# A change to a kernel

A Trainium2 kernel in Tile. Each change is traced through the code before it is run; then its result is given, and at the end why.

## The reference

~~~python
import jax, jax.numpy as jnp
from jax import lax
import numpy as np
D_MODEL = 2048
BATCH = 1
SEQ = 256
DEPTH = 1
MEM_LEN = 256
MLA_HEADS = 8
Q_LORA = 512
KV_LORA = 512
QK_NOPE = 128
QK_ROPE = 64
V_HEAD = 128
ROPE_THETA = 10000.0
MLA_OUT = MLA_HEADS * V_HEAD
CONV_WIDTH = 1024
CONV_K = 3
X_HEADS = 4
X_HEAD_DIM = 256
X_WIDTH = X_HEADS * X_HEAD_DIM
D_FF = 5632
FFN_CONV_K = 3
N_BRANCH = 3
Q_BLOCK = 128
EPS = 1e-6
SPLITS = (Q_LORA, KV_LORA, QK_ROPE, CONV_WIDTH, CONV_WIDTH, CONV_WIDTH, X_WIDTH, N_BRANCH * D_MODEL)
IN_COLS = Q_LORA + KV_LORA + QK_ROPE + 3 * CONV_WIDTH + X_WIDTH + N_BRANCH * D_MODEL
kernel_name = "hybrid_mla_shortconv_memxattn_convffn_encoder"
def rmsnorm(x, g):
    xf = x.astype(jnp.float32)
    y = xf * lax.rsqrt(jnp.mean(xf * xf, axis=-1, keepdims=True) + EPS)
    return (y * g.astype(jnp.float32)).astype(x.dtype)
def rope_angles(positions):
    inv_freq = jnp.power(ROPE_THETA, -jnp.arange(0, QK_ROPE, 2, dtype=jnp.float32) / QK_ROPE)
    ang = positions.astype(jnp.float32)[..., None] * inv_freq
    return jnp.cos(ang), jnp.sin(ang)
def apply_rope(t, cos, sin):
    tf = t.astype(jnp.float32)
    t1, t2 = jnp.split(tf, 2, axis=-1)
    out = jnp.concatenate([t1 * cos - t2 * sin, t1 * sin + t2 * cos], axis=-1)
    return out.astype(t.dtype)
def dwconv_centred(u, w):
    C = u.shape[-1]
    K = w.shape[0]
    return lax.conv_general_dilated(
        u, w[:, None, :].astype(u.dtype), window_strides=(1,), padding=[(K // 2, K // 2)],
        dimension_numbers=("NWC", "WIO", "NWC"), feature_group_count=C)
def mla_attention(q_nope, q_rope, k_nope, k_rope, v):
    B, S, H, _ = q_nope.shape
    nb = S // Q_BLOCK
    scale = (QK_NOPE + QK_ROPE) ** -0.5
    def blocks(t):
        return jnp.swapaxes(t.reshape((B, nb, Q_BLOCK) + t.shape[2:]), 0, 1)
    def one_block(qs):
        qn, qr = qs
        s = (jnp.einsum("bqhd,bkhd->bhqk", qn, k_nope)
             + jnp.einsum("bqhr,bkr->bhqk", qr, k_rope))
        p = jax.nn.softmax(s.astype(jnp.float32) * scale, axis=-1).astype(v.dtype)
        return jnp.einsum("bhqk,bkhd->bqhd", p, v)
    o = lax.map(one_block, (blocks(q_nope), blocks(q_rope)))
    return jnp.swapaxes(o, 0, 1).reshape(B, S, H * V_HEAD)
def memory_attention(q, mem_n, w_mem_kv):
    B, S, _ = q.shape
    M = mem_n.shape[1]
    kv = (mem_n @ w_mem_kv).reshape(B, M, 2, X_HEADS, X_HEAD_DIM)
    k, v = kv[:, :, 0], kv[:, :, 1]
    qh = q.reshape(B, S, X_HEADS, X_HEAD_DIM)
    s = jnp.einsum("bshd,bmhd->bhsm", qh, k).astype(jnp.float32) * (X_HEAD_DIM ** -0.5)
    p = jax.nn.softmax(s, axis=-1).astype(v.dtype)
    return jnp.einsum("bhsm,bmhd->bshd", p, v).reshape(B, S, X_WIDTH)
def hybrid_layer(x, mem, cos, sin, mix_norm, w_in, q_norm, w_uq, kv_norm, w_ukv, w_o_mla,
                 conv_w, w_out_conv, mem_norm, w_mem_kv, w_o_mem, gate_bias, w_o,
                 ffn_norm, w_up, ffn_conv_w, w_down):
    B, S, D = x.shape
    h = rmsnorm(x, mix_norm)
    z = h @ w_in
    idx = np.cumsum(np.array(SPLITS))[:-1].tolist()
    c_q, c_kv, k_r, cv, cb, cc, q_x, g = jnp.split(z, idx, axis=-1)
    q = (rmsnorm(c_q, q_norm) @ w_uq).reshape(B, S, MLA_HEADS, QK_NOPE + QK_ROPE)
    q_nope, q_rope = q[..., :QK_NOPE], q[..., QK_NOPE:]
    q_rope = apply_rope(q_rope, cos[:, :, None, :], sin[:, :, None, :])
    kv = (rmsnorm(c_kv, kv_norm) @ w_ukv).reshape(B, S, MLA_HEADS, QK_NOPE + V_HEAD)
    k_nope, v = kv[..., :QK_NOPE], kv[..., QK_NOPE:]
    k_rope = apply_rope(k_r, cos, sin)
    y_mla = mla_attention(q_nope, q_rope, k_nope, k_rope, v) @ w_o_mla
    y_conv = (cb * dwconv_centred(cc * cv, conv_w)) @ w_out_conv
    y_mem = memory_attention(q_x, rmsnorm(mem, mem_norm), w_mem_kv) @ w_o_mem
    gates = jax.nn.sigmoid((g + gate_bias).astype(jnp.float32)).astype(x.dtype)
    gates = gates.reshape(B, S, N_BRANCH, D)
    merged = gates[:, :, 0] * y_mla + gates[:, :, 1] * y_conv + gates[:, :, 2] * y_mem
    x = x + merged @ w_o
    u = dwconv_centred(rmsnorm(x, ffn_norm) @ w_up, ffn_conv_w)
    a, b = jnp.split(u, 2, axis=-1)
    x = x + (jax.nn.silu(a) * b) @ w_down
    return x
def setup_inputs(seed: int = 0) -> dict:
    key = jax.random.key(seed)
    ks = jax.random.split(key, 24)
    L = DEPTH
    f32 = jnp.float32
    def nrm(k, shape, scale):
        return jax.random.normal(k, shape, f32) * scale
    def gain(k, shape):
        return 1.0 + 0.01 * jax.random.normal(k, shape, f32)
    return {
        "x": nrm(ks[0], (BATCH, SEQ, D_MODEL), 1.0),
        "mem": nrm(ks[1], (BATCH, MEM_LEN, D_MODEL), 1.0),
        "positions": jnp.broadcast_to(jnp.arange(SEQ, dtype=jnp.int32), (BATCH, SEQ)),
        "mix_norm": gain(ks[2], (L, D_MODEL)),
        "w_in": nrm(ks[3], (L, D_MODEL, IN_COLS), D_MODEL ** -0.5),
        "q_norm": gain(ks[4], (L, Q_LORA)),
        "w_uq": nrm(ks[5], (L, Q_LORA, MLA_HEADS * (QK_NOPE + QK_ROPE)), Q_LORA ** -0.5),
        "kv_norm": gain(ks[6], (L, KV_LORA)),
        "w_ukv": nrm(ks[7], (L, KV_LORA, MLA_HEADS * (QK_NOPE + V_HEAD)), KV_LORA ** -0.5),
        "w_o_mla": nrm(ks[8], (L, MLA_OUT, D_MODEL), MLA_OUT ** -0.5),
        "conv_w": nrm(ks[9], (L, CONV_K, CONV_WIDTH), CONV_K ** -0.5),
        "w_out_conv": nrm(ks[10], (L, CONV_WIDTH, D_MODEL), CONV_WIDTH ** -0.5),
        "mem_norm": gain(ks[11], (L, D_MODEL)),
        "w_mem_kv": nrm(ks[12], (L, D_MODEL, 2 * X_WIDTH), D_MODEL ** -0.5),
        "w_o_mem": nrm(ks[13], (L, X_WIDTH, D_MODEL), X_WIDTH ** -0.5),
        "gate_bias": nrm(ks[14], (L, N_BRANCH * D_MODEL), 0.01),
        "w_o": nrm(ks[15], (L, D_MODEL, D_MODEL), D_MODEL ** -0.5),
        "ffn_norm": gain(ks[16], (L, D_MODEL)),
        "w_up": nrm(ks[17], (L, D_MODEL, 2 * D_FF), D_MODEL ** -0.5),
        "ffn_conv_w": nrm(ks[18], (L, FFN_CONV_K, 2 * D_FF), FFN_CONV_K ** -0.5),
        "w_down": nrm(ks[19], (L, D_FF, D_MODEL), D_FF ** -0.5),
        "final_norm": gain(ks[20], (D_MODEL,)),
    }
def reference(x, mem, positions, mix_norm, w_in, q_norm, w_uq, kv_norm, w_ukv, w_o_mla,
              conv_w, w_out_conv, mem_norm, w_mem_kv, w_o_mem, gate_bias, w_o,
              ffn_norm, w_up, ffn_conv_w, w_down, final_norm):
    cos, sin = rope_angles(positions)
    for l in range(DEPTH):
        x = hybrid_layer(x, mem, cos, sin, mix_norm[l], w_in[l], q_norm[l], w_uq[l], kv_norm[l],
                         w_ukv[l], w_o_mla[l], conv_w[l], w_out_conv[l], mem_norm[l],
                         w_mem_kv[l], w_o_mem[l], gate_bias[l], w_o[l], ffn_norm[l], w_up[l],
                         ffn_conv_w[l], w_down[l])
    return rmsnorm(x, final_norm)
_drawn_inputs = setup_inputs
def setup_inputs(seed=0):
    import zlib
    import numpy as np
    out = dict(_drawn_inputs(seed))
    spreads = {}
    factors = {'mix_norm': 5.858,
     'q_norm': 64.0,
     'kv_norm': 64.0,
     'mem_norm': 64.0,
     'gate_bias': 33.803,
     'ffn_norm': 64.0,
     'final_norm': 32.94}
    for name, (base, spread) in spreads.items():
        noise = np.random.default_rng([zlib.crc32(name.encode()), seed]).standard_normal(out[name].shape)
        drawn = base * np.exp(spread * noise) if base else spread * noise
        out[name] = __import__('jax').numpy.asarray(drawn.astype(out[name].dtype))
    for name, factor in factors.items():
        out[name] = (out[name] * factor).astype(out[name].dtype)
    return out
~~~

## The kernel

This version passes the check below.

~~~python
import math
from contextlib import ExitStack
import numpy as np
import concourse.bass as bass
import concourse.tile as tile
from concourse import mybir
from concourse._compat import with_exitstack
from concourse.masks import make_identity
F32 = mybir.dt.float32
F32R = mybir.dt.float32r
I32 = mybir.dt.int32
AF = mybir.ActivationFunctionType
ALU = mybir.AluOpType
AX = mybir.AxisListType
PSUM = bass.MemoryType.PSUM
P = 128
D = 2048
T = 256
KC = D // P
QL = 512
HEADS = 8
NOPE = 128
ROPE = 64
VD = 128
CW = 1024
XH = 4
XD = 256
FF = 5632
NFF = FF // P
NG = 2
GF = NFF // NG
EPS = 1e-6
WB = 2048
COLS = {}
_n = 0
for _name, _w in (
    ("mix", KC), ("mem", KC), ("qn", 4), ("kvn", 4), ("ffn", KC), ("fin", KC),
    ("gb", 3 * KC), ("cw", 3 * 8), ("invf", 1), ("sign", 1),
):
    COLS[_name] = _n
    _n += _w
NCOLS = _n
def _parts(c, bits, n):
    out = []
    for _ in range(n - 1):
        m, e = math.frexp(c)
        part = math.ldexp(round(math.ldexp(m, bits)), e - bits)
        out.append(part)
        c -= part
    out.append(c)
    return [float(np.float32(x)) for x in out]
TWO_PI = 2.0 * math.pi
WAKE = 8
TAIL = 4
STEP = 4096.0
COARSE = _parts(TWO_PI * STEP, 7, 5)
FINE = _parts(TWO_PI, 11, 4)
MAGIC = 12582912.0
PI_IN = 3.1415925
@with_exitstack
def tile_kernel(ctx: ExitStack, tc: tile.TileContext, a, out):
    nc = tc.nc
    ctx.enter_context(nc.allow_low_precision(reason="float32r halves hold float32 exactly"))
    const = ctx.enter_context(tc.tile_pool(name="const", bufs=1))
    raws = ctx.enter_context(tc.tile_pool(name="raws", bufs=3))
    his = ctx.enter_context(tc.tile_pool(name="his", bufs=3))
    los = ctx.enter_context(tc.tile_pool(name="los", bufs=2))
    slots = ctx.enter_context(tc.tile_pool(name="slots", bufs=54))
    tmp = ctx.enter_context(tc.tile_pool(name="tmp", bufs=2))
    tiny = ctx.enter_context(tc.tile_pool(name="tiny", bufs=2))
    mmps = ctx.enter_context(tc.tile_pool(name="mmps", bufs=5, space=PSUM))
    atps = ctx.enter_context(tc.tile_pool(name="atps", bufs=3, space=PSUM))
    def f32(ap):
        return ap.bitcast(F32)
    def slot(name, dtype=F32):
        return slots.tile([P, 2 * T], dtype, tag="slot", name=name)
    def half(t, i):
        return t[:, i * T : (i + 1) * T]
    def temp(name):
        tag, bufs = {"hl": ("hl", 2), "t": ("t", 3), "s": ("s", 2), "sq": ("sq", 3)}.get(name, ("w", 8))
        return tmp.tile([P, T], F32, tag=tag, name=name, bufs=bufs)
    cols = const.tile([P, NCOLS], F32, name="cols")
    nc.scalar.dma_start(cols, a["cols"])
    taps = const.tile([P, 6 * NFF], F32, name="taps")
    def col(name, i=0):
        if name == "fcw":
            return taps[:, i : i + 1]
        c = COLS[name] + i
        return cols[:, c : c + 1]
    ident = const.tile([P, P], F32, name="ident")
    make_identity(nc, ident)
    ones = const.tile([P, P], F32, name="ones")
    nc.gpsimd.memset(ones, 1.0)
    mhalf = const.tile([P, 2], F32, name="mhalf")
    nc.gpsimd.memset(mhalf, -0.5)
    def load(src, n=WB, pieces=1):
        raw = raws.tile([P, WB], F32, tag="raw", name="raw")
        w = n // pieces
        for i in range(pieces):
            s = slice(i * w, (i + 1) * w)
            nc.sync.dma_start(raw[:, s], src[:, s])
            yield raw
    def halves(raw, n=WB, pieces=1):
        hi = his.tile([P, WB], F32R, tag="hi", name="hi")
        lo = los.tile([P, WB], F32R, tag="lo", name="lo")
        w = n // pieces
        for i in range(pieces):
            s = slice(i * w, (i + 1) * w)
            nc.scalar.activation(hi[:, s], raw[:, s], AF.Copy)
            nc.vector.tensor_tensor(lo[:, s], raw[:, s], f32(hi[:, s]), op=ALU.subtract)
        return hi, lo
    def block(src, n=WB):
        return halves(next(load(src, n)), n)
    def psum(pool=mmps, tag="mm"):
        return pool.tile([P, 2 * T], F32, tag=tag, name="ps")
    def mm(hi, lo, off, xs):
        ps = psum()
        acc(ps, hi, lo, off, xs, True, True)
        return ps
    def acc(ps, hi, lo, off, xs, first, final):
        n = len(xs)
        for k, x in enumerate(xs):
            s = slice(off + k * P, off + (k + 1) * P)
            start, stop = first and k == 0, final and k == n - 1
            if stop:
                nc.tensor.matmul(ps[:, 0:T], lo[:, s], x[:, 0:T], start=False, stop=False)
                nc.tensor.matmul(ps, hi[:, s], x, start=start, stop=True)
            else:
                nc.tensor.matmul(ps, hi[:, s], x, start=start, stop=False)
                nc.tensor.matmul(ps[:, 0:T], lo[:, s], x[:, 0:T], start=False, stop=False)
    def acc1(ps, hi, lo, off, xs, first, final):
        p1 = ps[:, 0:T]
        n = len(xs)
        for k, x in enumerate(xs):
            s = slice(off + k * P, off + (k + 1) * P)
            start, stop = first and k == 0, final and k == n - 1
            nc.tensor.matmul(p1, hi[:, s], x[:, 0:T], start=start, stop=False)
            nc.tensor.matmul(p1, lo[:, s], x[:, 0:T], start=False, stop=False)
            nc.tensor.matmul(p1, hi[:, s], x[:, T:], start=False, stop=stop)
    def mm1(hi, lo, off, xs):
        ps = psum()
        acc1(ps, hi, lo, off, xs, True, True)
        return ps[:, 0:T]
    def total(ps):
        hl = temp("hl")
        nc.scalar.activation(hl, ps[:, T:], AF.Copy)
        t = temp("t")
        nc.vector.tensor_tensor(t, ps[:, 0:T], hl, op=ALU.add)
        return t
    def split(dst, src, gain=None):
        w = dst.shape[1] // 2
        if gain is None:
            nc.scalar.activation(dst[:, 0:w], src, AF.Copy)
            nc.vector.tensor_tensor(dst[:, w:], src, f32(dst[:, 0:w]), op=ALU.subtract)
        else:
            nc.scalar.activation(dst[:, 0:w], src, AF.Copy, scale=gain)
            nc.vector.scalar_tensor_tensor(
                dst[:, w:], src, gain, f32(dst[:, 0:w]), op0=ALU.mult, op1=ALU.subtract
            )
    def scaled(p1, by, name, gain=None):
        t = temp("t")
        nc.vector.tensor_tensor(t, p1, by, op=ALU.mult)
        d = slot(name, F32R)
        split(d, t, gain)
        return d
    def square_sum(sq, t, first):
        if first:
            nc.scalar.activation(sq, t, AF.Square)
        else:
            s = temp("s")
            nc.scalar.activation(s, t, AF.Square)
            nc.vector.tensor_tensor(sq, sq, s, op=ALU.add)
    def feature_sums(sq):
        ps = atps.tile([P, 2 * T], F32, tag="at", name="psm")
        for h in range(2):
            nc.tensor.matmul(
                ps[:, h : h + 1], sq[:, h * P : (h + 1) * P], ones[:, 0:1], start=True, stop=True
            )
        return ps[:, 0:2]
    def rsqrt(e, name):
        r = const.tile([P, 2], F32, name=name + "r")
        nc.gpsimd.tensor_tensor(r, e, mhalf, op=ALU.pow)
        return r
    def norm_factor(sq, n, name):
        e = tiny.tile([P, 2], F32, tag=name + "e", name=name + "e")
        nc.vector.tensor_scalar(e, feature_sums(sq), 1.0 / n, EPS, op0=ALU.mult, op1=ALU.add)
        return rsqrt(e, name)
    def spread(r, dst=None):
        ps = atps.tile([P, 2 * T], F32, tag="at", name="pss")
        for h in range(2):
            dg = tmp.tile([P, P], F32, tag="dg", name="dg")
            nc.vector.tensor_scalar(dg, ident, r[:, h : h + 1], None, op0=ALU.mult)
            nc.tensor.matmul(ps[:, h * P : (h + 1) * P], ones, dg, start=True, stop=True)
        if dst is None:
            return ps[:, 0:T]
        nc.scalar.activation(dst, ps[:, 0:T], AF.Copy)
        return dst
    class Tokens:
        def __init__(self, src, gain, name):
            self.src, self.gain, self.name = src, gain, name
            self.raw, self.xs, self.sq = [], [], temp("sq")
        def load(self, n):
            i = len(self.raw)
            t = self.raw[-1][0] if i % 2 else slots.tile([P, 2 * T], F32, tag="raw", name="xr", bufs=4)
            o = (i % 2) * T
            nc.sync.dma_start(t[:, o : o + n * T], self.src[:, i * T : (i + n) * T])
            self.raw += [(t, (i + j) % 2) for j in range(n)]
        def split(self, i):
            d = slot(f"{self.name}{i}", F32R)
            split(d, half(*self.raw[i]), col(self.gain, i))
            self.xs.append(d)
    def square(tok, k):
        square_sum(tok.sq, half(*tok.raw[k]), k == 0)
    win = iter(range(a["win"].shape[0]))
    def wblock():
        return block(a["win"][next(win)])
    wake = psum(atps, "at")
    for i in range(WAKE):
        nc.tensor.matmul(wake[:, 0:P], ones, ident, start=True, stop=True)
    tok = Tokens(a["xT"], "mix", "h")
    xs = tok.xs
    wl = [load(a["wkv"][b], pieces=4) for b in range(3)]
    for i in range(4):
        tok.load(1)
        raw = next(wl[0])
        wl[0] = wl[0] if i < 3 else raw
    for b in range(1, 3):
        for i in range(4):
            if i % 2 == 0:
                tok.load(2)
            raw = next(wl[b])
        wl[b] = raw
    for i in range(2):
        tok.load(2)
    first = [psum(atps, "at") for _ in range(2)] + [psum() for _ in range(2)]
    for b in range(4):
        raw = wl[b] if b < 3 else next(load(a["wkv"][b]))
        hi, lo = halves(raw, pieces=4)
        for k in range(4 * b, 4 * b + 4):
            tok.split(k)
            for i in range(4):
                acc1(first[i], hi, lo, (4 * (k % 4) + i) * P, [xs[k]], k == 0, k == KC - 1)
            square(tok, k)
    nc.scalar.dma_start(taps, a["taps"])
    def latent(p1, z, sq, gain, i):
        split(z, p1, col(gain, i))
        square_sum(sq, p1, i == 0)
    mem = Tokens(a["memT"], "mem", "m")
    ms = mem.xs
    zkv = [slot(f"zkv{i}", F32R) for i in range(4)]
    zq = [slot(f"zq{i}", F32R) for i in range(4)]
    kvsq, qsq = temp("sq"), temp("sq")
    for i in range(4):
        latent(first[i][:, 0:T], zkv[i], kvsq, "kvn", i)
    for i in range(4):
        latent(mm1(*wblock(), 0, xs), zq[i], qsq, "qn", i)
        if i == 0:
            rs = norm_factor(tok.sq, D, "x")
            rsb = spread(rs, const.tile([P, T], F32, name="rsb"))
            rs2 = const.tile([P, 2], F32, name="rs2")
            nc.vector.tensor_tensor(rs2, rs, rs, op=ALU.mult)
            rs2b = const.tile([P, T], F32, name="rs2b")
            nc.vector.tensor_tensor(rs2b, rsb, rsb, op=ALU.mult)
        for _ in range(2):
            mem.load(2)
        for k in range(4 * i, 4 * i + 4):
            mem.split(k)
            square(mem, k)
    def latent_factor(sq, name, scale):
        e = tiny.tile([P, 2], F32, tag=name + "e", name=name + "e")
        nc.vector.scalar_tensor_tensor(
            e, feature_sums(sq), 1.0 / QL, rs2, op0=ALU.mult, op1=ALU.mult
        )
        nc.vector.tensor_scalar(e, e, EPS, None, op0=ALU.add)
        f = const.tile([P, 2], F32, name=name + "f")
        nc.vector.scalar_tensor_tensor(f, rsqrt(e, name), scale, rs, op0=ALU.mult, op1=ALU.mult)
        return f
    kx = []
    pend = []
    mb = slot("mb")
    for i in range(8):
        pend.append(mm1(*block(a["wmk"][i]), 0, ms))
        if i == 1:
            spread(norm_factor(mem.sq, D, "m"), half(mb, 0))
        if i >= 1:
            for ps in pend:
                kx.append(scaled(ps, half(mb, 0), f"kx{len(kx)}"))
            pend = []
    def values(src, n, nblk, xs, name):
        ps = [psum() for _ in range(2)]
        for b in range(nblk):
            hi, lo = block(src[n * nblk + b])
            for k in range(4):
                x = xs[b * 4 + k]
                s = slice(k * 512, (k + 1) * 512)
                start, stop = b + k == 0, b == nblk - 1 and k == 3
                for h in range(2):
                    xh = x[:, h * P : (h + 1) * P]
                    xl = x[:, T + h * P : T + (h + 1) * P]
                    nc.tensor.matmul(ps[h], xh, hi[:, s], start=start, stop=False)
                    nc.tensor.matmul(ps[h], xh, lo[:, s], start=False, stop=False)
                    nc.tensor.matmul(ps[h], xl, hi[:, s], start=False, stop=stop)
        vs = []
        for h in range(2):
            vh, vl = slot(f"{name}h{n}{h}", F32R), slot(f"{name}l{n}{h}", F32R)
            nc.scalar.activation(vh, ps[h], AF.Copy)
            nc.vector.tensor_tensor(vl, ps[h], f32(vh), op=ALU.subtract)
            vs.append((vh, vl))
        return vs
    vx = []
    fb = const.tile([P, 2 * T], F32, name="fb")
    for n in range(2):
        vx.append(values(a["wmv"], n, 4, ms, "vx"))
        f = latent_factor(*((kvsq, "kv", 1.0), (qsq, "q", (NOPE + ROPE) ** -0.5))[n])
        spread(f, half(fb, n))
    pos = half(slot("pos", I32), 0)
    nc.scalar.dma_start(pos, a["pos"])
    ang = temp("ang")
    nc.vector.tensor_copy(ang, pos)
    nc.vector.tensor_scalar(ang, ang, col("invf"), None, op0=ALU.mult)
    for unit, parts in ((TWO_PI * STEP, COARSE), (TWO_PI, FINE)):
        n = temp("n")
        nc.vector.tensor_scalar(n, ang, 1.0 / unit, MAGIC, op0=ALU.mult, op1=ALU.add)
        nc.vector.tensor_scalar(n, n, MAGIC, None, op0=ALU.subtract)
        for c in parts:
            nc.vector.scalar_tensor_tensor(ang, n, -c, ang, op0=ALU.mult, op1=ALU.add)
    nc.vector.tensor_scalar(ang, ang, PI_IN, -PI_IN, op0=ALU.min, op1=ALU.max)
    rot = slot("rot")
    cos, sin = half(rot, 0), half(rot, 1)
    neg = temp("neg")
    nc.vector.tensor_scalar(neg, ang, -1.0, None, op0=ALU.mult)
    nc.vector.tensor_tensor(neg, neg, ang, op=ALU.max)
    nc.vector.tensor_scalar(neg, neg, -1.0, math.pi / 2, op0=ALU.mult, op1=ALU.add)
    nc.scalar.activation(sin, ang, AF.Sin)
    nc.scalar.activation(cos, neg, AF.Sin)
    nc.vector.tensor_scalar(sin, sin, col("sign"), None, op0=ALU.mult)
    def rope(x, w):
        sw = slot("sw")
        for q in range(4):
            o = q ^ 1
            nc.scalar.dma_start(
                sw[q * 32 : (q + 1) * 32, 0 : w * T], x[o * 32 : (o + 1) * 32, 0 : w * T]
            )
        for i in range(w):
            nc.vector.tensor_tensor(half(x, i), half(x, i), cos, op=ALU.mult)
            nc.vector.tensor_tensor(half(sw, i), half(sw, i), sin, op=ALU.mult)
            nc.vector.tensor_tensor(half(x, i), half(x, i), half(sw, i), op=ALU.add)
    def products(q, k):
        return [(q[:, 0:T], k[:, 0:T]), (q[:, T:], k[:, 0:T]), (q[:, 0:T], k[:, T:])]
    def attend(terms, row, vslices, name, res):
        ps = atps.tile([P, 2 * T], F32, tag="at", name="pss")
        for h in range(2):
            for i, (q, k) in enumerate(terms):
                nc.tensor.matmul(
                    half(ps, h), q[:, h * P : (h + 1) * P], k, start=i == 0, stop=i == len(terms) - 1
                )
        nm = tiny.tile([P, 2], F32, tag="nm", name="nm")
        nc.vector.tensor_reduce(
            nm, ps.rearrange("p (h k) -> p h k", h=2), axis=AX.X, op=ALU.max, negate=True
        )
        sm = tiny.tile([P, 2], F32, tag="sm", name="sm")
        p = slot("p")
        for h in range(2):
            nc.scalar.activation(
                half(p, h), half(ps, h), AF.Exp, bias=nm[:, h : h + 1], accum_out=sm[:, h : h + 1]
            )
        rc = tiny.tile([P, 2], F32, tag="rc", name="rc")
        nc.vector.reciprocal(rc, sm)
        for h in range(2):
            nc.vector.scalar_tensor_tensor(
                half(p, h), half(p, h), rc[:, h : h + 1], row, op0=ALU.mult, op1=ALU.mult
            )
        yield
        pst = atps.tile([P, 2 * T], F32, tag="at", name="pst")
        for c in range(2):
            for h in range(2):
                o = c * T + h * P
                nc.tensor.transpose(
                    pst[:, o : o + P], p[:, h * T + c * P : h * T + (c + 1) * P], ident
                )
        ph, pl = slot("ph", F32R), slot("pl", F32R)
        nc.scalar.activation(ph, pst, AF.Copy)
        nc.vector.tensor_tensor(pl, pst, f32(ph), op=ALU.subtract)
        yield
        for j, v in enumerate(vslices):
            po = atps.tile([P, 2 * T], F32, tag="at", name="po")
            for c, (vh, vl) in enumerate(v):
                nc.tensor.matmul(po[:, 0:T], vh, half(ph, c), start=c == 0, stop=False)
                nc.tensor.matmul(po[:, 0:T], vl, half(ph, c), start=False, stop=False)
                nc.tensor.matmul(po[:, 0:T], vh, half(pl, c), start=False, stop=c == 1)
            o = slot(f"{name}{j}", F32R)
            split(o, po[:, 0:T])
            res.append(o)
    oa, om = [], []
    kn, qn, qr, vn = {}, {}, {}, {}
    def latent_head(h):
        r = slice(64 * (h % 2), 64 * (h % 2) + 64)
        e = half(qr[h // 2], h % 2)
        c = slice((h % 4) * P, (h % 4 + 1) * P)
        return attend(
            products(qn[h], kn[h]) + [(e, krs[:, 0:T]), (e[r], krs[r, T:])], half(fb, 0),
            [[(vh[:, c], vl[:, c]) for vh, vl in vn[h // 4]]], f"oa{h}_", oa,
        )
    def memory_head(h):
        vsl = []
        for j in range(2):
            c = slice((h % 2) * T + j * P, (h % 2) * T + (j + 1) * P)
            vsl.append([(vh[:, c], vl[:, c]) for vh, vl in vx[h // 2]])
        return attend(
            products(qx[2 * h], kx[2 * h]) + products(qx[2 * h + 1], kx[2 * h + 1]), half(mb, 0),
            vsl, f"om{h}_", om,
        )
    flying = []
    def advance(start=None):
        for g in list(flying):
            if next(g, 0) == 0:
                flying.remove(g)
        if start is not None:
            next(start)
            flying.append(start)
    raw = next(load(a["wkr"], KC * ROPE))
    wk = his.tile([P, WB], F32R, tag="hi", name="wk")
    wk4 = wk.rearrange("p (k h c) -> p k h c", k=KC, h=2)
    raw3 = raw[:, 0 : KC * ROPE].rearrange("p (k c) -> p k c", k=KC)
    nc.scalar.activation(wk4[:, :, 0, :], raw3, AF.Copy)
    nc.vector.tensor_tensor(wk4[:, :, 1, :], raw3, f32(wk4[:, :, 0, :]), op=ALU.subtract)
    ps = psum()
    for k, x in enumerate(xs):
        nc.tensor.matmul(ps, wk[:, k * P : (k + 1) * P], x, start=k == 0, stop=k == KC - 1)
    both = total(ps)
    qx = []
    for i in range(8):
        qx.append(scaled(mm1(*wblock(), 0, xs), rsb, f"qx{i}", XD**-0.5))
        if i == 0:
            fold = tmp.tile([P, P], F32, tag="dg", name="fold")
            for h in range(2):
                nc.vector.tensor_tensor(
                    fold[:, 64 * h : 64 * h + 64], ident[:, 0:64], ident[:, 64:], op=ALU.add
                )
            ps = atps.tile([P, 2 * T], F32, tag="at", name="psk")
            nc.tensor.matmul(ps[:, 0:T], fold, both, start=True, stop=True)
            kr = slot("kr")
            nc.vector.tensor_tensor(half(kr, 0), ps[:, 0:T], rsb, op=ALU.mult)
            rope(kr, 1)
            krs = slot("krs", F32R)
            split(krs, half(kr, 0))
        advance(memory_head(i // 2) if i % 2 == 1 else None)
    def conv(x, dst, w, wi, wn):
        nc.scalar.activation(dst, x, AF.Copy, scale=col(w, wn + wi))
        nc.vector.scalar_tensor_tensor(
            dst[:, 1:T], x[:, 0 : T - 1], col(w, wi), dst[:, 1:T], op0=ALU.mult, op1=ALU.add
        )
        nc.vector.scalar_tensor_tensor(
            dst[:, 0 : T - 1], x[:, 1:T], col(w, 2 * wn + wi), dst[:, 0 : T - 1],
            op0=ALU.mult, op1=ALU.add,
        )
    yc = []
    def gated_conv():
        for i in range(8):
            v = temp("cv")
            nc.scalar.activation(v, mm1(*wblock(), 0, xs), AF.Copy)
            yield
            nc.vector.tensor_tensor(v, mm1(*wblock(), 0, xs), v, op=ALU.mult)
            nc.vector.tensor_tensor(v, v, rs2b, op=ALU.mult)
            u = temp("u")
            conv(v, u, "cw", i, 8)
            yield
            t = temp("t")
            nc.vector.tensor_tensor(t, mm1(*wblock(), 0, xs), rsb, op=ALU.mult)
            nc.vector.tensor_tensor(u, u, t, op=ALU.mult)
            y = slot(f"yc{i}", F32R)
            split(y, u)
            yc.append(y)
            yield
    def keys(b):
        hi, lo = block(a["wuk"][b])
        for i in range(4):
            kn[4 * b + i] = scaled(mm1(hi, lo, i * 4 * P, zkv), half(fb, 0), f"kn{4 * b + i}")
    def queries(b):
        hi, lo = block(a["wuq"][b])
        for i in range(4):
            qn[4 * b + i] = scaled(mm1(hi, lo, i * 4 * P, zq), half(fb, 1), f"qn{4 * b + i}")
    def rotary_queries():
        hi, lo = block(a["wuq"][2])
        for i in range(2):
            q = slot("qr")
            for j in range(2):
                p1 = mm1(hi, lo, (2 * i + j) * 4 * P, zq)
                nc.vector.tensor_tensor(half(q, j), p1, half(fb, 1), op=ALU.mult)
            rope(q, 2)
            lows = slot("ql", F32R)
            for j in range(2):
                d = slot(f"qr{2 * i + j}", F32R)
                for e in range(2):
                    r, o = (slice(64 * n, 64 * n + 64) for n in (e, 1 - e))
                    x, low = half(q, j)[r], half(lows, j)[r]
                    nc.scalar.activation(half(d, e)[r], x, AF.Copy)
                    nc.vector.tensor_tensor(low, x, f32(half(d, e)[r]), op=ALU.subtract)
                    nc.gpsimd.dma_start(half(d, e)[o], low)
                qr[2 * i + j] = d
    gc = gated_conv()
    next(gc)
    advance()
    todo = [rotary_queries, lambda: keys(0), lambda: vn.update({0: values(a["wuv"], 0, 1, zkv, "vn")}),
            lambda: queries(0), 0, 1, 2, 3, lambda: keys(1),
            lambda: vn.update({1: values(a["wuv"], 1, 1, zkv, "vn")}), lambda: queries(1),
            4, None, 5, None, 6, None, 7, None, None]
    for job in todo:
        next(gc, None)
        if callable(job):
            job()
            advance()
        else:
            advance(None if job is None else latent_head(job))
    for _ in gc:
        pass
    mg = [slot(f"mg{i}", F32R) for i in range(KC)]
    for pair in range(KC // 2):
        ms_ = [None, None]
        for br, (w, src) in enumerate((("woa", oa), ("woc", yc), ("wom", om))):
            gs = []
            for j in range(2):
                hi, lo = wblock()
                t = total(mm(hi, lo, 0, xs))
                nc.vector.tensor_tensor(t, t, rsb, op=ALU.mult)
                g = temp(f"g{j}")
                nc.scalar.activation(g, t, AF.Sigmoid, bias=col("gb", br * KC + 2 * pair + j))
                gs.append(g)
            hi, lo = block(a[w][pair])
            for j in range(2):
                t = total(mm(hi, lo, j * 8 * P, src))
                if br == 0:
                    ms_[j] = temp(f"mg{j}")
                    nc.vector.tensor_tensor(ms_[j], t, gs[j], op=ALU.mult)
                else:
                    nc.vector.tensor_tensor(t, t, gs[j], op=ALU.mult)
                    nc.vector.tensor_tensor(ms_[j], ms_[j], t, op=ALU.add)
        for j in range(2):
            split(mg[2 * pair + j], ms_[j])
    x2 = [slot(f"xr{i}") for i in range(KC // 2)]
    h2 = []
    fsq = temp("sq")
    for i in range(KC):
        if i % 2 == 0:
            nc.sync.dma_start(x2[i // 2], a["xT"][:, i * T : (i + 2) * T])
        hi, lo = block(a["wo"][i])
        t = total(mm(hi, lo, 0, mg))
        x = half(x2[i // 2], i % 2)
        nc.vector.tensor_tensor(x, x, t, op=ALU.add)
        d = slot(f"h2_{i}", F32R)
        split(d, x, col("ffn", i))
        h2.append(d)
        square_sum(fsq, x, i == 0)
    rfb = []
    def up(c):
        ps = [mm(*block(a["wup"][2 * c + part]), 0, h2) for part in range(2)]
        if not rfb:
            rfb.append(spread(norm_factor(fsq, D, "f"), half(fb, 0)))
        ab = []
        for part in range(2):
            t = total(ps[part])
            u = temp(f"u{part}")
            nc.vector.tensor_tensor(u, t, rfb[0], op=ALU.mult)
            v = temp(f"v{part}")
            conv(u, v, "fcw", part * NFF + c, 2 * NFF)
            ab.append(v)
        s = temp("si")
        nc.scalar.activation(s, ab[0], AF.Silu)
        nc.vector.tensor_tensor(s, s, ab[1], op=ALU.mult)
        f = slot(f"f{c}", F32R)
        split(f, s)
        return f
    osq = temp("sq")
    wdn = iter(range(a["wdn"].shape[0]))
    def down(fs, tiles, last):
        n = len(fs) // 2
        for i in range(tiles):
            ps = psum()
            for b in range(2):
                hi, lo = block(a["wdn"][next(wdn)], n=n * P)
                acc(ps, hi, lo, 0, fs[b * n : (b + 1) * n], b == 0, b == 1)
            x = half(x2[i // 2], i % 2)
            nc.vector.tensor_tensor(x, x, total(ps), op=ALU.add)
            if last:
                square_sum(osq, x, i == 0)
                nc.scalar.activation(x, x, AF.Copy, scale=col("fin", i))
    ready = []
    for g in range(NG):
        fs = ready + [up(c) for c in range(g * GF + len(ready), (g + 1) * GF)]
        ready = [up((g + 1) * GF)] if g < NG - 1 else []
        last = g == NG - 1
        down(fs, KC - TAIL if last else KC, last)
    gains = slot("gains")
    nc.scalar.dma_start(gains, a["fing"])
    rows = []
    for h in range(2):
        pt = atps.tile([P, 2 * T], F32, tag="at", name="ptr")
        for c in range(TAIL):
            src = half(x2[(KC - TAIL + c) // 2], c % 2)
            nc.tensor.transpose(pt[:, c * P : (c + 1) * P], src[:, h * P : (h + 1) * P], ident)
        rows.append(slot(f"rows{h}"))
        nc.scalar.activation(rows[h], pt, AF.Copy)
    rest = tiny.tile([P, 2], F32, tag="rest", name="rest")
    nc.vector.tensor_scalar(rest, feature_sums(osq), 1.0 / D, EPS, op0=ALU.mult, op1=ALU.add)
    po = [psum() for _ in range(2)]
    def part(h, c, hi, lo, k):
        f = fs[c]
        fh, fl = f[:, h * P : (h + 1) * P], f[:, T + h * P : T + (h + 1) * P]
        s = slice(k * 512, (k + 1) * 512)
        nc.tensor.matmul(po[h], fh, hi[:, s], start=c == 0, stop=False)
        nc.tensor.matmul(po[h], fh, lo[:, s], start=False, stop=False)
        nc.tensor.matmul(po[h], fl, hi[:, s], start=False, stop=c == GF - 1)
    def finish(h):
        y, junk = slot(f"y{h}"), slot("junk")
        nc.vector.tensor_tensor(y, po[h], rows[h], op=ALU.add)
        m = tiny.tile([P, 2], F32, tag="om", name="om")
        nc.scalar.activation(junk, y, AF.Square, accum_out=m[:, 0:1])
        nc.vector.tensor_tensor(y, y, gains, op=ALU.mult)
        nc.vector.tensor_scalar(
            m[:, 1:2], m[:, 0:1], 1.0 / D, rest[:, h : h + 1], op0=ALU.mult, op1=ALU.add
        )
        r = tiny.tile([P, 1], F32, tag="or", name="or")
        nc.gpsimd.tensor_tensor(r, m[:, 1:2], mhalf[:, 0:1], op=ALU.pow)
        dg = tmp.tile([P, P], F32, tag="dg", name="dg")
        nc.vector.tensor_scalar(dg, ident, r, None, op0=ALU.mult)
        ps = atps.tile([P, 2 * T], F32, tag="at", name="pso")
        nc.tensor.matmul(ps[:, 0:P], ones, dg, start=True, stop=True)
        nc.scalar.activation(y, y, AF.Copy, scale=r)
        o = (KC - TAIL) * T + h * TAIL * P
        nc.scalar.dma_start(out[:, o : o + TAIL * P], y)
        for i in range((KC - TAIL) // 2):
            x = x2[i].rearrange("p (j t) -> p j t", j=2)[:, :, h * P : (h + 1) * P]
            for j in range(2):
                nc.vector.tensor_tensor(x[:, j], x[:, j], ps[:, 0:P], op=ALU.mult)
            dst = out[:, 2 * i * T : 2 * (i + 1) * T].rearrange("p (j t) -> p j t", j=2)
            nc.sync.dma_start(dst[:, :, h * P : (h + 1) * P], x)
    kept = []
    for b in range(0, GF, 4):
        raw = raws.tile([P, WB], F32, tag="raw", name="raw")
        n = min(4, GF - b)
        for j in range(n // 2):
            nc.sync.dma_start(raw[:, j * 1024 : (j + 1) * 1024], a["wdt"][b // 2 + j])
        hi, lo = halves(raw, n * 512)
        if b + 8 > GF:
            kept += [(b + k, hi, lo, k) for k in range(n)]
            continue
        for k in range(n):
            for h in range(2):
                part(h, b + k, hi, lo, k)
    for h in range(2):
        for args in kept:
            part(h, *args)
        finish(h)
def _rows(w):
    k, n = w.shape
    return w.reshape(k // P, P, n // P, P).transpose(2, 1, 0, 3)
def _blocks(w, per):
    t = _rows(w)
    n, p, kc, c = t.shape
    return t.reshape(n // per, per, p, kc, c).transpose(0, 2, 1, 3, 4).reshape(n // per, p, -1)
def _wide(w, per):
    k, n = w.shape
    t = w.reshape(k // (P * per), per, P, n // 512, 512).transpose(3, 0, 2, 1, 4)
    return t.reshape(-1, P, per * 512)
def _colmajor(v):
    return np.asarray(v).reshape(-1, P).T
def _layout(x, mem, positions, mix_norm, w_in, q_norm, w_uq, kv_norm, w_ukv, w_o_mla, conv_w,
            w_out_conv, mem_norm, w_mem_kv, w_o_mem, gate_bias, w_o, ffn_norm, w_up, ffn_conv_w,
            w_down, final_norm):
    def feature_major(t):
        return t[0].T.reshape(KC, P, T).transpose(1, 0, 2).reshape(P, KC * T)
    o_kr = 2 * QL
    o_c = o_kr + ROPE
    o_qx = o_c + 3 * CW
    o_g = o_qx + XH * XD
    r = np.arange
    order = [r(QL), r(o_qx, o_g)]
    for i in range(8):
        order += [o_c + part * CW + i * P + r(P) for part in (0, 2, 1)]
    for pair in range(KC // 2):
        order += [o_g + br * D + 2 * pair * P + r(2 * P) for br in range(3)]
    h = r(HEADS)[:, None]
    nope = (h * (NOPE + ROPE) + r(NOPE)).ravel()
    rot = (h * (NOPE + ROPE) + NOPE + r(ROPE)).ravel()
    keys = (h * (NOPE + VD) + r(NOPE)).ravel()
    vals = (h * (NOPE + VD) + NOPE + r(VD)).ravel()
    inv_freq = (10000.0 ** (-r(0, ROPE, 2) / ROPE)).astype(np.float32)
    sign = np.where(r(P) % 64 < 32, -1.0, 1.0).astype(np.float32)
    cols = [
        _colmajor(mix_norm[0]), _colmajor(mem_norm[0]), _colmajor(q_norm[0]),
        _colmajor(kv_norm[0]), _colmajor(ffn_norm[0]), _colmajor(final_norm),
        _colmajor(gate_bias[0]), _colmajor(conv_w[0]),
        inv_freq[r(P) % 32][:, None], sign[:, None],
    ]
    per = GF // 2
    dn = w_down[0].reshape(2 * NG, per, P, KC, P).transpose(0, 3, 2, 1, 4)
    dn = dn.reshape(NG, 2, KC, P, per * P).transpose(0, 2, 1, 3, 4)
    dn = dn.reshape(2 * NG * KC, P, per * P)[: 2 * (NG * KC - TAIL)]
    up = _blocks(w_up[0], 1).reshape(2, NFF, P, WB).transpose(1, 0, 2, 3).reshape(2 * NFF, P, WB)
    return {
        "xT": feature_major(x),
        "memT": feature_major(mem),
        "pos": np.broadcast_to(positions[0], (P, T)),
        "cols": np.concatenate(cols, axis=1),
        "taps": _colmajor(ffn_conv_w[0]),
        "wkv": _wide(w_in[0][:, QL : 2 * QL], 4),
        "wkr": w_in[0][:, o_kr:o_c].reshape(KC, P, ROPE).transpose(1, 0, 2).reshape(P, KC * ROPE),
        "win": _blocks(w_in[0][:, np.concatenate(order)], 1),
        "wmk": _blocks(w_mem_kv[0][:, : XH * XD], 1),
        "wmv": _wide(w_mem_kv[0][:, XH * XD :], 4),
        "wuk": _blocks(w_ukv[0][:, keys], 4),
        "wuv": _wide(w_ukv[0][:, vals], 4),
        "wuq": _blocks(w_uq[0][:, np.concatenate([nope, rot])], 4),
        "woa": _blocks(w_o_mla[0], 2),
        "woc": _blocks(w_out_conv[0], 2),
        "wom": _blocks(w_o_mem[0], 2),
        "wo": _blocks(w_o[0], 1),
        "wup": up,
        "wdn": dn,
        "wdt": _wide(w_down[0][(NG - 1) * GF * P :, D - TAIL * P :], 2),
        "fing": np.broadcast_to(final_norm[D - TAIL * P :], (P, TAIL * P)),
    }
def kernel(**inputs):
    import concourse.bacc as _bacc
    from concourse.bass_utils import run_bass_kernel_spmd as _run
    laid = _layout(**{k: np.asarray(v) for k, v in inputs.items()})
    nc = _bacc.Bacc("TRN2", target_bir_lowering=False, num_devices=1)
    arrays, aps = {}, {}
    for name, v in laid.items():
        v = np.ascontiguousarray(v)
        arrays[f"in_{name}"] = v
        aps[name] = nc.dram_tensor(
            f"in_{name}", v.shape, mybir.dt.from_np(v.dtype), kind="ExternalInput"
        ).ap()
    out = nc.dram_tensor("out_0", (P, KC * T), F32, kind="ExternalOutput").ap()
    with tile.TileContext(nc, schedule_with_timeline_sim=True) as tc:
        tile_kernel(tc, aps, out)
    res = _run(nc, [arrays], core_ids=[0]).results[0]["out_0"]
    n = KC - TAIL
    res = np.asarray(res)
    left = res[:, : n * T].reshape(P, n, T).transpose(2, 1, 0).reshape(T, n * P)
    right = res[:, n * T :].reshape(P, 2, TAIL * P).transpose(1, 0, 2).reshape(T, TAIL * P)
    return np.concatenate([left, right], axis=1)[None]
~~~

## The check

Each version is built for the chip and then run in the instruction-level simulator with its race detector on. The run must end, and the outputs must be finite and agree with the reference within bounds. A version can fail by a data race, a semaphore race, a deadlock, NaN or inf, wrong values, a read of memory that it has not written, or a refusal by the build. The simulator fills memory that was never written with NaN and refuses most reads of bytes that still belong to an earlier tile. Tile gives a tile its slot at its first write; tiles of one tag take their slots in the order in which the code first writes them, while other ready work may be reordered; a deadlock over slots is found when the kernel is built.

## Change 1, to the kernel above

~~~diff
--- before.py
+++ after.py
@@ -56,6 +56,7 @@
 COARSE = _parts(TWO_PI * STEP, 7, 5)
 FINE = _parts(TWO_PI, 11, 4)
 MAGIC = 12582912.0
+OUT_SHAPE = (2, P, KC * P)
 PI_IN = 3.1415925
 @with_exitstack
 def tile_kernel(ctx: ExitStack, tc: tile.TileContext, a, out):
@@ -603,19 +604,18 @@
     rest = tiny.tile([P, 2], F32, tag="rest", name="rest")
     nc.vector.tensor_scalar(rest, feature_sums(osq), 1.0 / D, EPS, op0=ALU.mult, op1=ALU.add)
     po = [psum() for _ in range(2)]
-    def part(h, c, hi, lo, k):
+    def part(h, c, hi, lo):
         f = fs[c]
         fh, fl = f[:, h * P : (h + 1) * P], f[:, T + h * P : T + (h + 1) * P]
-        s = slice(k * 512, (k + 1) * 512)
-        nc.tensor.matmul(po[h], fh, hi[:, s], start=c == 0, stop=False)
-        nc.tensor.matmul(po[h], fh, lo[:, s], start=False, stop=False)
-        nc.tensor.matmul(po[h], fl, hi[:, s], start=False, stop=c == GF - 1)
+        nc.tensor.matmul(po[h], fh, hi, start=c == 0, stop=False)
+        nc.tensor.matmul(po[h], fh, lo, start=False, stop=False)
+        nc.tensor.matmul(po[h], fl, hi, start=False, stop=c == GF - 1)
+    left = (KC - TAIL) * P
     def finish(h):
         y, junk = slot(f"y{h}"), slot("junk")
         nc.vector.tensor_tensor(y, po[h], rows[h], op=ALU.add)
         m = tiny.tile([P, 2], F32, tag="om", name="om")
         nc.scalar.activation(junk, y, AF.Square, accum_out=m[:, 0:1])
-        nc.vector.tensor_tensor(y, y, gains, op=ALU.mult)
         nc.vector.tensor_scalar(
             m[:, 1:2], m[:, 0:1], 1.0 / D, rest[:, h : h + 1], op0=ALU.mult, op1=ALU.add
         )
@@ -625,28 +625,42 @@
         nc.vector.tensor_scalar(dg, ident, r, None, op0=ALU.mult)
         ps = atps.tile([P, 2 * T], F32, tag="at", name="pso")
         nc.tensor.matmul(ps[:, 0:P], ones, dg, start=True, stop=True)
-        nc.scalar.activation(y, y, AF.Copy, scale=r)
-        o = (KC - TAIL) * T + h * TAIL * P
-        nc.scalar.dma_start(out[:, o : o + TAIL * P], y)
+        res = raws.tile([P, WB], F32, tag="raw", name="res")
+        g = slot(f"g{h}")
+        nc.vector.tensor_tensor(g, y, gains, op=ALU.mult)
+        nc.scalar.activation(res[:, left:], g, AF.Copy, scale=r)
+        by = ps[:, 0:P].unsqueeze(1).to_broadcast([P, 2, P])
         for i in range((KC - TAIL) // 2):
             x = x2[i].rearrange("p (j t) -> p j t", j=2)[:, :, h * P : (h + 1) * P]
-            for j in range(2):
-                nc.vector.tensor_tensor(x[:, j], x[:, j], ps[:, 0:P], op=ALU.mult)
-            dst = out[:, 2 * i * T : 2 * (i + 1) * T].rearrange("p (j t) -> p j t", j=2)
-            nc.sync.dma_start(dst[:, :, h * P : (h + 1) * P], x)
+            o = res[:, 2 * i * P : 2 * (i + 1) * P].rearrange("p (j t) -> p j t", j=2)
+            nc.vector.tensor_tensor(o, x, by, op=ALU.mult)
+            if i % 2:
+                s = slice(2 * (i - 1) * P, 2 * (i + 1) * P)
+                nc.sync.dma_start(out[h][:, s], res[:, s])
+            elif i == 0:
+                nc.sync.dma_start(out[h][:, left:], res[:, left:])
     kept = []
     for b in range(0, GF, 4):
         raw = raws.tile([P, WB], F32, tag="raw", name="raw")
         n = min(4, GF - b)
         for j in range(n // 2):
             nc.sync.dma_start(raw[:, j * 1024 : (j + 1) * 1024], a["wdt"][b // 2 + j])
-        hi, lo = halves(raw, n * 512)
-        if b + 8 > GF:
-            kept += [(b + k, hi, lo, k) for k in range(n)]
+        if n == 4:
+            hi, lo = halves(raw)
+            hls = [tuple(t[:, k * 512 : (k + 1) * 512] for t in (hi, lo)) for k in range(4)]
+        else:
+            hls = [(slot("wh", F32R), slot("wl", F32R)) for _ in range(n)]
+            for k, (hi, lo) in enumerate(hls):
+                src = raw[:, k * 512 : (k + 1) * 512]
+                nc.scalar.activation(hi, src, AF.Copy)
+                nc.vector.tensor_tensor(lo, src, f32(hi), op=ALU.subtract)
+        todo = [(b + k, *hl) for k, hl in enumerate(hls)]
+        if b + 12 > GF:
+            kept += todo
             continue
-        for k in range(n):
+        for args in todo:
             for h in range(2):
-                part(h, b + k, hi, lo, k)
+                part(h, *args)
     for h in range(2):
         for args in kept:
             part(h, *args)
@@ -732,12 +746,12 @@
         aps[name] = nc.dram_tensor(
             f"in_{name}", v.shape, mybir.dt.from_np(v.dtype), kind="ExternalInput"
         ).ap()
-    out = nc.dram_tensor("out_0", (P, KC * T), F32, kind="ExternalOutput").ap()
+    out = nc.dram_tensor("out_0", OUT_SHAPE, F32, kind="ExternalOutput").ap()
     with tile.TileContext(nc, schedule_with_timeline_sim=True) as tc:
         tile_kernel(tc, aps, out)
     res = _run(nc, [arrays], core_ids=[0]).results[0]["out_0"]
     n = KC - TAIL
     res = np.asarray(res)
-    left = res[:, : n * T].reshape(P, n, T).transpose(2, 1, 0).reshape(T, n * P)
-    right = res[:, n * T :].reshape(P, 2, TAIL * P).transpose(1, 0, 2).reshape(T, TAIL * P)
+    left = res[:, :, : n * P].reshape(2, P, n, P).transpose(0, 3, 2, 1).reshape(T, n * P)
+    right = res[:, :, n * P :].reshape(T, TAIL * P)
     return np.concatenate([left, right], axis=1)[None]
~~~

### Trace

1. The diff, hunk by hunk.
- Hunk 1 adds `OUT_SHAPE = (2, P, KC * P)` = (2, 128, 2048).
- Hunk 2: `part` takes ready-sliced `hi`, `lo`. It adds `left` = 12·128 = 1536 and removes the in-place `y *= gains`. It touches `po[h]` (tag "mm").
- Hunk 3, `finish`: a new tile `res` in `raws` (tag "raw", bufs 3), a new slot `g{h}`, a broadcast operand `by` on PSUM tile `pso` (tag "at"), and new output DMAs from `res`.
- Hunk 3, tail loop: the last block is split into "slot" tiles `wh`, `wl`. The keep test goes from `b + 8 > GF` to `b + 12 > GF`. It touches tags "raw", "hi" (bufs 3), "lo" (bufs 2) and "slot" (bufs 54).
- Hunk 4: the output tensor's shape and the host reassembly.

2. Tail loop by hand. GF = 44 // 2 = 22, so b = 0, 4, 8, 12, 16, 20, with n = 4 except n = 2 at b = 20.
- Old test `b + 8 > 22`: kept b = 16 and b = 20. That is two `halves` calls, so two "lo" tiles were held, equal to `los` bufs = 2.
- New test `b + 12 > 22`: b = 8 gives 20, not kept. b = 12 gives 24, kept, and so are 16 and 20.
- b = 12 and b = 16 use `halves(raw)`: two "hi" and two "lo" tiles. b = 20 uses four "slot" tiles and no "lo".

3. Does the longer hold deadlock on "lo"? Call the tiles L0, L4, L8, L12, L16, sharing two slots.
- L8 needs L0 released. L0's readers are `part(h, 0..3)` for both h, issued in the loop.
- L12 needs L4 released, and L16 needs L8 released. L8's readers are `part(h, 8..11)`, which need only `fs`, `po` and block 8.
- L12 and L16 are held until `part(1, …)` has read them. No line after the loop calls `halves` or `block`, so no third "lo" tile is asked for.
- With the b = 20 block in `halves`, three kept blocks would share two "lo" slots, and its "lo" tile would wait until `part(0, 12..15)` and `part(1, 12..15)` have read block 12. The `else:` branch with `slot("wh", F32R), slot("wl", F32R)` is what spares block 20 that wait.
- "hi": H12 and H16 hold two of three slots, and nothing more is requested.

4. Tag "raw" in `raws`, three slots. The order of first writes is raw(0) … raw(20), `res` of h = 0, `res` of h = 1.
- Each raw tile is released after its `activation` and `tensor_tensor` copies, which wait only on the slots of steps 3 and 5.
- The two `res` tiles need two of the three slots of raw(12), raw(16) and raw(20) released. Both copies precede `finish` and depend on nothing in it.
- The two `res` tiles can be live together inside three slots, so there is no cycle here.

5. Tag "slot", 54 slots. Live count at the tail, in write order:
- `x2` 8, `fs` 22, `gains` 1, `rows` 2, `wh`/`wl` 4: 37.
- `finish(0)` adds `y0`, `junk`, `g0`: 40. `finish(1)` adds three more, at most 43.
- `h2` (16 tiles) has its last reader in `up(43)`, which produces `fs[21]` and depends on nothing in the tail. A tail tile that waits for those slots gets them.
- 43 ≤ 54. No pool's bufs or tile size changes, so SBUF use is unchanged: `res` is [128, 2048] F32 like the other "raw" tiles.

6. Operands of `part`. For n = 4, `t[:, k*512:(k+1)*512]` equals the old `hi[:, s]`, and `halves(raw)` defaults to n = WB = 2048 = 4·512.
- For b = 20, `range(n // 2)` is j = 0: `raw[:, 0:1024]` is loaded from `a["wdt"][10]`. `wdt` has 2816 / 256 = 11 blocks, so index 10 is the last. The reads are `raw[:, 0:512]` and `raw[:, 512:1024]`, both written.
- `wh`, `wl` are [128, 512] F32R, written whole before `part` reads them. The same instruction pair with an F32R destination serves `halves`.
- Accumulation order per `po[h]`: c = 0 … 11 in the loop, then 12 … 21 from `kept`. `start=c == 0` comes first and `stop=c == GF - 1` last. `po[0]` and `po[1]` are separate tiles of one bank each, so one group's start clears no bits of the other.

7. Values in `finish`. The Square with `accum_out` still reads the ungained `y`. Now `g = y * gains` and `res[:, left:] = g * r`, 512 columns, the same product as before. With the in-place multiply removed, its wait on the ScalarE read of `y` goes as well, and `y` is no longer written after that read.

8. The broadcast multiply.
- `x` has shape [128, 2, 128], steps 256 and 1. `o` = `res[:, 256i : 256(i+1)]` viewed as [128, 2, 128]. `by` is `ps[:, 0:128]` with a step of 0 on the middle dim.
- `ps[:, 0:P]` is written by `matmul(ps[:, 0:P], ones, dg, start=True, stop=True)`, giving r of token t in column t on every partition. `by` stays inside those 128 columns.
- The Trainium skill, page "PSUM — Partial Sum Buffer", states that a VectorE instruction may take at most one tensor input from PSUM. Here only `by` is in PSUM, while `x` and `o` are in SBUF.
- The Trainium skill, page "SBUF — State Buffer", states that partitions come from dim 0 alone and later dims step along the partition. Dim 0 is untouched, and the later steps are 0 and 1 elements. Whether the builder offers `unsqueeze` and `to_broadcast` on a PSUM access pattern is not shown in the printed lines.
- Only VectorE reads `pso`, after the matmul it depends on. The ScalarE activation touches SBUF only, so no second engine meets that bank.

9. Do the output DMAs read only written bytes, and cover `out[h]`?
- i = 0 writes columns 0–255, then DMAs `res[:, 1536:2048]`, written by the activation above the loop.
- i = 1 writes 256–511 and DMAs s = 0:512.
- i = 3 DMAs 512:1024, written at i = 2 and 3.
- i = 5 DMAs 1024:1536, written at i = 4 and 5.
- The four ranges are disjoint and cover 0–2047. `out[0]` and `out[1]` are disjoint. Each DMA follows its writers in program order on tile `res`, which Tile tracks.

10. Host reassembly. `res[h, p, k·128 + t]` for k = 2i + j < 12 holds feature k·128 + p of token h·128 + t. Reshape to (2, P, n, P) = (h, p, k, t); `transpose(0, 3, 2, 1)` gives (h, t, k, p); reshape to (256, 1536) puts the token in the row and k·128 + p in the column. The right part has token h·128 + p on the partition and 512 features along it, so `reshape(T, TAIL * P)` is direct. The `fin` gain on the left tiles is still applied in `down`.

11. Weighing. The hold of three blocks fits: two "lo" tiles in two slots, with the third block moved to "slot" tiles. No unwritten read, overlap or index error was found. The riskiest new access is `by`, the zero-step PSUM read, whose data is closed by `nc.tensor.matmul(ps[:, 0:P], ones, dg, start=True, stop=True)`; a build refusal of that operand is the remaining doubt. The version should pass.

Verdict before the run: it passes the check (chance of passing: 88 in 100).

### Result

The version passed the check.

## Why change 1 passed

A near version gave wrong values:

~~~text
output 0 (1, 256, 2048): relative error 4.114e-01 (under 2e-2 is asked for); farthest at (0, 231, 1909): 42.48789978027344 for -78.94898986816406
~~~

From that version to this one:

~~~diff
--- before.py
+++ after.py
@@ -648,5 +648,5 @@
         if n == 4:
             hi, lo = halves(raw)
-            hls = [(t[:, k * 512 : (k + 1) * 512] for t in (hi, lo)) for k in range(4)]
+            hls = [tuple(t[:, k * 512 : (k + 1) * 512] for t in (hi, lo)) for k in range(4)]
         else:
             hls = [(slot("wh", F32R), slot("wl", F32R)) for _ in range(n)]
@@ -656,5 +656,5 @@
                 nc.vector.tensor_tensor(lo, src, f32(hi), op=ALU.subtract)
         todo = [(b + k, *hl) for k, hl in enumerate(hls)]
-        if b + 8 > GF:
+        if b + 12 > GF:
             kept += todo
             continue
~~~

The weight slices handed to `part` are the most fragile place. `tuple(t[:, k * 512 : (k + 1) * 512] for t in (hi, lo))` cuts both slices while `k` has its value for that trip, so chunk `b + k` of `fs` meets its own 512 weight columns.

The deciding rule is Python's and comes from the code, not from a skill page or the message: a bare generator reads `k` only when it is consumed. The near version lacks `tuple`, so `*hl` in `todo` consumes the generators after the comprehension has ended with `k` = 3. All four entries become columns 1536:2048 of `hi` and `lo`.

In the five blocks with `n == 4` (b = 0, 4, 8, 12, 16), three chunks each get the wrong weights, 15 of 22. Those bytes are written and ordered, so the result is finite and only the comparison fails. `po[h]` feeds output features 1536 to 2047, and the message's farthest element, (0, 231, 1909), lies there, in half h = 1.

The other line that differs, `b + 8 > GF` against `b + 12 > GF`, only moves block 12's `part` calls after the loop; each `po[h]` still accumulates c = 0 to 21 in order, so that line changes no value. The slots also hold. `b + 12 > GF` keeps blocks 12, 16 and 20. Only two of them take "lo" tiles, against `bufs=2`, because block 20 uses `slot("wh", F32R), slot("wl", F32R)`.

The trace in hindsight. Step 3 decided the forecast: two held "lo" tiles against two slots, with block 20 in "slot" tiles. The counts recount correctly: 37, 40 and 43 of 54 slots as upper bounds (step 5 counts all 8 `x2` tiles, though `x2[6]` and `x2[7]` are last read by the transposes into `ptr`), 11 blocks in `wdt`, four DMA ranges covering columns 0 to 2047.

Step 6 stated that the slice "equals the old `hi[:, s]`". That is true only because `tuple` evaluates the generator at once, which the step never tested and the near version's run exposes.

Step 8 rested on unprinted builder behaviour for `unsqueeze` and `to_broadcast` on PSUM. The pass settles that the build accepts the operand and the simulator's values agree. The zero-step PSUM read on a chip is not run.

To carry over. When a change replaces an index argument with slices built in a nested comprehension, check that each slice is evaluated inside its own trip, since a bare generator reads the loop variable only when consumed. Write out the column range that each entry ends up with.
